# A change to a kernel

A Trainium2 kernel in raw Bass. Each change is traced through the code before it is run; then its result is given, and at the end why.

## The inputs

From the reference program:

~~~python
D_MODEL = 1024
BATCH = 1
SEQ = 512
DEPTH = 2
DEC_BATCH = 8
DEC_SEQ = 16
PAST_LEN = 256
CHUNK = 64
N_EVEN = (DEPTH + 1) // 2
N_ODD = DEPTH // 2
RMS_EPS = 1e-6
LN_EPS = 1e-5
CONF_DIM = 512
CONF_WIDTH = 31
SSD_HEADS = 8
SSD_HEAD_DIM = 64
SSD_DIM = SSD_HEADS * SSD_HEAD_DIM
SSD_STATE = 128
SSD_GROUPS = 2
SSD_CONV = 4
SSD_XBC = SSD_DIM + 2 * SSD_GROUPS * SSD_STATE
SSD_CHUNK = CHUNK
EV_PROJ = 2 * CONF_DIM + SSD_DIM + SSD_XBC + SSD_HEADS
EV_MIX = CONF_DIM + SSD_DIM
SC_DIM = 512
SC_WIDTH = 3
FOX_HEADS = 8
FOX_HEAD_DIM = 64
FOX_DIM = FOX_HEADS * FOX_HEAD_DIM
Q_BLOCK = 128
OD_PROJ = 3 * SC_DIM + 3 * FOX_DIM + FOX_HEADS
OD_MIX = SC_DIM + FOX_DIM
MEM_TOKENS = 256
MEM_HEADS = 4
MEM_HEAD_DIM = 128
MEM_DIM = MEM_HEADS * MEM_HEAD_DIM
FFN_DIM = -(-8 * D_MODEL // (3 * 256)) * 256
kernel_name = 'hybrid_stream_encoder_step'
~~~

The reference program's inputs, by name, type and shape:

~~~text
x_prompt: float32 [1, 512, 1024]
x_sample: float32 [8, 16, 1024]
state_conf_conv: float32 [1, 8, 30, 512]
state_ssd_conv: float32 [1, 8, 3, 1024]
state_ssd: float32 [1, 8, 8, 64, 128]
state_sconv: float32 [1, 8, 2, 512]
cache_fox_k: float32 [1, 8, 256, 8, 64]
cache_fox_v: float32 [1, 8, 256, 8, 64]
cache_fox_logf: float32 [1, 8, 256, 8]
cache_mem_k: float32 [2, 8, 256, 4, 128]
cache_mem_v: float32 [2, 8, 256, 4, 128]
mem_prompt: float32 [1, 256, 1024]
norm_mix_g: float32 [2, 1024]
norm_cross_g: float32 [2, 1024]
norm_mem_g: float32 [2, 1024]
norm_ffn_g: float32 [2, 1024]
ev_w_in: float32 [1, 1024, 2568]
ev_w_out: float32 [1, 1024, 1024]
conf_dw_w: float32 [1, 31, 512]
conf_dw_b: float32 [1, 512]
conf_ln_g: float32 [1, 512]
conf_ln_b: float32 [1, 512]
ssd_conv_w: float32 [1, 4, 1024]
ssd_conv_b: float32 [1, 1024]
ssd_dt_bias: float32 [1, 8]
ssd_a_log: float32 [1, 8]
ssd_d: float32 [1, 8]
ssd_norm_g: float32 [1, 512]
od_w_in: float32 [1, 1024, 3080]
od_w_out: float32 [1, 1024, 1024]
sconv_w: float32 [1, 3, 512]
fox_q_norm_g: float32 [1, 64]
fox_k_norm_g: float32 [1, 64]
fox_f_bias: float32 [1, 8]
xa_wq: float32 [2, 1024, 512]
xa_wk: float32 [2, 1024, 512]
xa_wv: float32 [2, 1024, 512]
xa_wo: float32 [2, 512, 1024]
xa_q_norm_g: float32 [2, 128]
xa_k_norm_g: float32 [2, 128]
ffn_w1: float32 [2, 1024, 2816]
ffn_w3: float32 [2, 1024, 2816]
ffn_w2: float32 [2, 2816, 1024]
~~~

## The kernel

This version passes the check below. Parts that the changes do not touch are left out, as marked.

~~~python
from contextlib import ExitStack
import numpy as np
import concourse.bass as bass
from concourse import mybir
F32 = mybir.dt.float32
F32R = mybir.dt.float32r
BF16 = mybir.dt.bfloat16
ALU = mybir.AluOpType
ACT = mybir.ActivationFunctionType
AX_X = mybir.AxisListType.X
P = 128
D = 1024
KD = D // P
SEQ, REQ, STEP = 512, 8, 16
NS = REQ * STEP
T = SEQ + NS
# ... lines 17 to 21 left out
CONF, CW = 512, 31
XBC, XW = 1024, 4
SC, SW = 512, 3
NH = 8
HD = 64
MH, MT = 4, 256
# ... lines 28 to 30 left out
XBC_ROW = XPROMPT + REQ * XREQ
SPROMPT, SREQ = SW - 1 + SEQ, SW - 1 + STEP
SC_ROW = SPROMPT + REQ * SREQ
NCH = T // P
NSEG = SEQ // P + REQ
KALL = PAST + STEP
NEG = -1e30
RING = 4
WCH = 2048
LAYERS = 2
# ... lines 41 to 44 left out
for _n, _w in (("ident", P), ("ones", P), ("half", P), ("identb", P // 2), ("cmaskb", P // 2), ("lmaskb", P // 2),
               ("smaskb", P // 2), ("selb", 2 * P), ("hotb", NH), ("d8", NH), ("nd16", P), ("odd", 2),
               ("r16", P), ("m16", STEP)):
# ... lines 48 to 64 stand in the diff
TILE0 = {k: v[0] for k, v in TILE.items() if k != "_"}
APPLIED, NORM, _a, _m = {}, [], 0, 0
for _n, _c in ([("mem", 16), ("mix0", 8)] + [(f"mk{l}.{j}", 0) for l in range(2) for j in range(4)]
# ... lines 68 to 71 left out
    _a, _m = _a + _c, _m + (_c == 0)
# ... lines 73 to 84 stand in the diff
    CHUNKS.extend(("w_" + name, i, width, ends(i)) for i in range(count))
def _pairs(tile):
    return lambda i: TILE0[tile] + 2 * i + 2
def _cross_ffn(l):
    _chunks("q" + l, 2, WCH, _pairs("q" + l))
    _chunks("wo" + l, 4, 4 * 256, _pairs("wo" + l))
    for half in "ab":
        for name in ("up" + l + half, "down" + l + half):
            PIECE0[name] = PIECE0["_"]
# ... lines 94 to 105 stand in the diff
for _n, _c in (("cgu", 4), ("gb", 2), ("fqk", 4)):
    PIECE0[_n] = PIECE0["_"]
    PIECE0["_"] += 2 * _c
# ... lines 109 to 114 stand in the diff
    FOX.insert(_at, ("run", _p, 0))
# ... lines 116 to 123 left out
NX = 10
SCALE_X = 128 ** -0.5
QUARTERS = [(e, hp) for e in range(2) for hp in range(2)]
def build(nc, dram):
    ctx = ExitStack()
    with ctx:
        def sb(name, shape):
            return ctx.enter_context(nc.sbuf_tensor(name, shape, F32))
        def sem(name):
            return ctx.enter_context(nc.semaphore(name))
        const = sb("const", [P, CONST["_"]])
        par = sb("par", [P, PAR["_"]])
        def cst(name, rows=P):
            o, n = CONST[name]
            return const[0:rows, o:o + n]
        def cstb(name, rows=P):
            return cst(name, rows).bitcast(BF16)
        def pr(name, i=0, rows=P):
            o = PAR[name][0] + i
            return par[0:rows, o:o + 1]
# ... lines 144 to 146 left out
        sq = work[:, 0:2, :]
        rstd = sb("rstd", [P, 2, T])
        tmp = work[:, 2:4, :]
        mkT = sb("mkT", [P, LAYERS, MH, MT])
        mv = sb("mv", [P, LAYERS, 2, 512])
        small = sb("small", [P, 8])
        hot = ctx.enter_context(nc.sbuf_tensor("hot", [P, 2 * NH + 1 + P], F32R))
        csb = ctx.enter_context(nc.sbuf_tensor("cs_parts", [P, T], BF16))
        stats = sb("stats", [P, 2, 8])
        csend = sb("csend", [NH, NSEG])
        cdiag = sb("cdiag", [NH, NSEG, NH])
        decay = sb("decay", [P, NSEG, NH])
        toks = sb("toks", [P, 2, NCH, NH])
# ... lines 160 to 193 left out
        aglu = r(4, CONF_ROW)
        xbcp = r(KD, XBC_ROW)
        scan_room = r.at
        zs = r(4, T)
        memx = arena[:, scan_room:scan_room + KD * MT].rearrange("p (k m) -> p k m", k=KD)
        acc = r(4, T)
        xbcc = r(KD, T)
        xbcc_at = r.at - KD * T
        memh = arena[:, xbcc_at:xbcc_at + LAYERS * KD * MT].rearrange("p (l k m) -> p l k m", l=LAYERS, k=KD)
        hT = r(512)
# ... lines 204 to 209 stand in the diff
        Pm = [r(NH, P)]
# ... lines 211 to 224 left out
        cgu = front[:, CGU_AT:HS1_AT].rearrange("p (j s) -> p j s", j=4)
        r = Region(HS1_AT - KD * T + 2 * KD * T + 4 * KD * P)
# ... lines 227 to 233 stand in the diff
        kc = [r(2, 4, PAST)]
# ... lines 235 to 249 left out
        wf = work[:, :, :].rearrange("p a b -> p (a b)")
# ... lines 251 to 256 left out
        G = [ctx.enter_context(nc.psum_tensor(f"G{i}", [P, 1024], F32)) for i in range(2)]
        S = ctx.enter_context(nc.psum_tensor("S", [P, 2, 512], F32))
        Q = ctx.enter_context(nc.psum_tensor("Q", [P, 2, 512], F32))
        QF = Q[:, :, :].rearrange("p a b -> p (a b)")
# ... lines 261 to 270 left out
        ones_in, const_in, par_in, mem_in, pads_in = map(
            sem, ("ones_in", "const_in", "par_in", "mem_in", "pads_in"))
        x_in = [sem(f"x_in{i}") for i in range(KD // 2)]
        chunk_in = [sem(f"chunk_in{i}") for i in range(RING)]
        tile_done = sem("tile_done")
        read = [sem(f"read{i}") for i in range(2)]
# ... lines 277 to 280 left out
        sq_ready, sq_used = sem("sq_ready"), sem("sq_used")
        added = sem("added")
        stat_read, rstd_ready = sem("stat_read"), sem("rstd_ready")
        applied = sem("applied")
# ... lines 285 to 291 stand in the diff
            sem, ("scan_x", "scan_b", "scan_l", "scan_e", "scan_y", "scan_s", "scan_run"))
        btok_ready, lm_ready, ee_ready, run_off = map(sem, ("btok_ready", "lm_ready", "ee_ready", "run_off"))
# ... lines 294 to 304 left out
        values_in = [sem(f"values_in{i}") for i in range(2)]
        xcache_in = [sem(f"xcache_in{i}") for i in range(4)]
        sc_out = sem("sc_out")
# ... lines 308 to 314 stand in the diff
            eng.wait_ge(tile_done, n + 1)
        def read_wait(eng, n):
            eng.wait_ge(read[n % 2], n // 2 + 1)
# ... lines 318 to 382 left out
                    c += 1
# ... lines 384 to 392 stand in the diff
            for j in range(4):
                pool.dma_start(aglu[:, j, CPROMPT:].rearrange("p (r t) -> p r t", r=REQ)[:, :, 0:CW - 1],
                               dram["conf_state"][:, j]).then_inc(pads_in, 16)
# ... lines 396 to 422 stand in the diff
            read_wait(pool, TILE0["mv1"] + 1)
            store(dram["o_mv"], mv[:, :, :, :])
            pool.wait_ge(state_ready, NCH - 1)
# ... lines 426 to 449 left out
            tile_wait(pool, TILE0["fv"] + NCH - 1)
# ... lines 451 to 471 left out
            tile_wait(pool, TILE0["fqk"] + 7)
# ... lines 473 to 503 left out
        def _(pe):
            nsq, nready, nstat = [0], [0], [0]
            nS, nQ = [0, 0], [0, 0]
            def mm(out, lhsT, rhs, start, stop, **kw):
                return nc.tensor.matmul(out, lhsT, rhs, start=start, stop=stop, **kw)
            def chunk(c):
                pe.wait_ge(chunk_in[c % RING], 16 * (c // RING + 1))
                return c % RING
# ... lines 512 to 518 stand in the diff
                    if normed is not None:
                        pe.wait_ge(applied, normed + k)
                    w = ring[:, wslot, k * cols + col:k * cols + col + P]
                    first, last = k == 0, k == KT - 1
# ... lines 523 to 528 stand in the diff
                    begin(n, before)
# ... lines 530 to 542 left out
            def rows(buf):
                return lambda k: buf[:, k, :]
# ... lines 545 to 567 left out
            def projections(name, tiles, KT, rhs, cols=256, after=None, norm=None):
                normed = APPLIED[norm] - KD + 1 if norm else None
                for n in range(tiles):
                    if n % 2 == 0:
                        s = chunk(CHUNK[name] + n // 2)
                    project(TILE0[name] + n, s, n % 2 * P, KT, rhs, cols=cols, normed=None if n else normed)
                    if after:
                        after(n)
            def residual_stat(norms):
                pe.wait_ge(added, SUM_ADDS * (norms + 1))
# ... lines 578 to 594 stand in the diff
                    mm(out[:, 0:256], lhs(k), ring[:, sa, k * 256:(k + 1) * 256], k == 0, k == KD - 1,
                       skip_group_check=True)
                    m = mm(out[:, 256:512], lhs(k), ring[:, sc, k * 256:(k + 1) * 256], False, k == KD - 1,
                           skip_group_check=True)
# ... lines 599 to 626 stand in the diff
            pe.wait_ge(de_ready, 1)
# ... lines 628 to 639 stand in the diff
                fr = slice(c * P, (c + 1) * P)
# ... lines 641 to 706 left out
            def run_states(step):
# ... lines 708 to 711 left out
                for gr in range(2):
                    for i in range(2):
                        rows = slice(64 * (step // 2) + 32 * i, 64 * (step // 2) + 32 * i + 32)
                        m = mm(S[:, i, gr * 256:(gr + 1) * 256], brun[rows, step % 2, gr * P:(gr + 1) * P],
                               xdte[RUN % 2][rows, gr * 256:(gr + 1) * 256], True, True)
# ... lines 717 to 724 stand in the diff
                    scan_ahead(c + 1)
# ... lines 726 to 754 left out
            for i in range(2, 8):
                if i % 2 == 0:
                    s = chunk(CHUNK["evout"] + i // 2)
                project(n + i, s, i % 2 * P, KD, rows(h))
# ... lines 759 to 765 stand in the diff
                pe.wait_ge(stat_read, nstat[0])
# ... lines 767 to 830 left out
# ... lines 831 to 837 stand in the diff
# ... lines 838 to 844 left out
                    def down(j, i=0, before=None):
                        n, p = t0 + j, i * 4 + (p0 + 2 * j)
                        split_product(n, 0, p, KS, gs, before=before, stop=False)
                        read_wait(pe, t0 - 1)
                        split_product(n, 1, p + 1, HALF - KS, gs, start=KS)
                    with pe.Fori(0, KD // 2) as i:
# ... lines 851 to 862 stand in the diff
# ... lines 863 to 981 left out
        def _(act):
            nsq, nsum, nstat, nself = [0], [0], [0], [0]
            def A(*a, **k):
                return nc.scalar.activation(*a, **k)
            def own(ins):
                ins.then_inc(act_self, 1)
                nself[0] += 1
                act.wait_ge(act_self, nself[0])
            def square(src, width=T):
                if nsq[0] >= 2:
                    act.wait_ge(sq_used, SUMMED[nsq[0] - 2])
                A(sq[:, nsq[0] % 2, 0:width], src, ACT.Square).then_inc(sq_ready, 1)
                nsq[0] += 1
            def sums(tiles):
                nsum[0] += tiles
                act.wait_ge(sq_used, nsum[0])
                m = nstat[0]
                if m >= 2:
                    by_pool, count = NORM[m - 2]
                    act.wait_ge(mk_applied if by_pool else applied, count)
                nstat[0] += 1
                return rstd[:, m % 2, :]
            def inv_std(tiles, scale, eps=0, width=T):
                r = sums(tiles)[:, 0:width]
                A(r, QF[:, 0:width], ACT.Ln, scale=scale, bias=small[:, eps:eps + 1]).then_inc(stat_read, 1)
                act.wait_ge(stat_read, nstat[0])
                A(r, r, ACT.Exp, scale=-0.5).then_inc(rstd_ready, 1)
            def log_exp_table():
                nc.scalar.preload_act_table_set("natural_log_exp_and_others")
            def residual_inv_std(tiles):
                inv_std(tiles, 1.0 / D)
            def evacuate(dst, n, func=ACT.Copy, width=T, out=G):
                tile_wait(act, n)
                A(dst, out[n % 2][:, 0:width], func).then_inc(read[n % 2], 1)
# ... lines 1016 to 1025 left out
            def high_part(name, u, s, done, count, i=0):
# ... lines 1027 to 1029 left out
                act.wait_ge(done, count)
# ... lines 1031 to 1037 stand in the diff
                    act.wait_ge(added, SUM_ADDS * norms + max(1, j - 2))
                    A(sq[:, nsq[0] % 2, :], x[:, j, :], ACT.Square).then_inc(sq_ready, 1)
                    nsq[0] += 1
            def residual_squares(norms, name, after=None):
                for j in range(KD):
                    residual_square(norms, TILE0[name] + j, j)
                    if after:
                        after(j)
                residual_inv_std(2)
# ... lines 1047 to 1049 left out
            for k in range(KD):
                square(memx[:, k, :], MT)
# ... lines 1052 to 1110 stand in the diff
                fr = slice(c * P, (c + 1) * P)
                act.wait_ge(gated, c + 1)
                A(work[:, :, fr], h[:, 4:8, fr], ACT.Square).then_inc(gn_squared, 1)
# ... lines 1114 to 1143 left out
            def cross_and_ffn(l):
# ... lines 1145 to 1163 left out
                for it in range(NX + 2):
                    if it < NX:
# ... lines 1166 to 1172 stand in the diff
                    A(hs[:, 0, k, :], raw_tile(k), ACT.Copy).then_inc(h_hi, 1)
# ... lines 1174 to 1177 left out
                for half in "ab":
# ... lines 1179 to 1194 left out
                    for j in range(KD):
                        nxt = (down, j + 1) if j < KD - 1 else (f"up{l}b", 0)
                        if j < KD - 1 or half == "a":
# ... lines 1198 to 1205 stand in the diff
                act.wait_ge(applied, APPLIED["mix1"] - KD + k + 1)
                A(hs1[:, 0, k, :], h[:, k, :], ACT.Copy).then_inc(h1_hi, 1)
            t0 = TILE0["cgu"]
            def high_part1(q):
                if q < len(PIECES1):
                    high_part(*PIECES1[q], tile_done, t0 + max(0, q - 1))
# ... lines 1212 to 1222 stand in the diff
                evacuate(tmp[:, j % 2, :], t0 + 2 * j, out=GF)
# ... lines 1224 to 1247 left out
            for it in range(NFOX + 2):
                if it < NFOX:
# ... lines 1250 to 1256 stand in the diff
            v = nc.vector
            nself, nnorm, nadd = [0], [0], [0]
            def own(ins):
                ins.then_inc(dve_self, 1)
                nself[0] += 1
                dve.wait_ge(dve_self, nself[0])
# ... lines 1263 to 1280 left out
            def add_square(name, j):
                if j < 2:
                    return
                m = nnorm[0]
# ... lines 1285 to 1291 stand in the diff
                    v.tensor_tensor(total, total, sq[:, (j - 1) % 2, :], ALU.add).then_inc(added, 1)
                nadd[0] += 1
# ... lines 1294 to 1306 left out
            norm([(memh[:, l, k, :], memx[:, k, :]) for l in range(2) for k in range(KD)],
# ... lines 1308 to 1313 stand in the diff
                n = TILE0["dt"]
                tile_wait(dve, n)
                v.tensor_scalar(dtb[:, 1, :], G[n % 2][0:NH, 0:T], pr("dtb", 0, NH), None, ALU.add)\
                    .then_inc(read[n % 2], 1)
                read_wait(dve, n)
                v.scalar_tensor_tensor(out=dtb[:, 2, :], in0=dtb[:, 1, :], scalar=-1.0, in1=dtb[:, 1, :],
                                       op0=ALU.mult, op1=ALU.max).then_inc(dt_abs, 1)
            def subtract_mean():
                m = nnorm[0]
                dve.wait_ge(rstd_ready, m + 1)
                for k in range(4):
                    v.tensor_tensor(acc[:, k, :], acc[:, k, :], rstd[:, m % 2, :], ALU.subtract)\
                        .then_inc(applied, 1)
                nnorm[0] += 1
            taps_done = [0]
            def conv_taps(count):
                for at in range(taps_done[0], taps_done[0] + count):
                    j, w, i = at // (2 * CW), at % (2 * CW) // 2, at % 2
                    out = (acc[:, j, 0:SEQ], runs(acc[:, j, SEQ:T]))[i]
                    src = padded(aglu, j, 0, CPROMPT, CREQ, w)[i]
                    tap = pr("cw", j * CW + w)
                    if w == 0:
                        ins = v.tensor_scalar(out, src, tap, pr("cb", j), ALU.mult, ALU.add)
                    else:
                        dve.wait_ge(conv, at - 1)
                        ins = v.scalar_tensor_tensor(out=out, in0=src, scalar=tap, in1=out,
                                                     op0=ALU.mult, op1=ALU.add)
                    ins.then_inc(conv, 1)
                taps_done[0] += count
            dve.wait_ge(pads_in, 16 * 12)
            dve.wait_ge(small_ready, 3)
            for j in range(4):
# ... lines 1346 to 1349 left out
                v.tensor_tensor(a, tmp[:, j % 2, 0:SEQ], G[(n + 1) % 2][:, 0:SEQ], ALU.mult)
# ... lines 1351 to 1363 stand in the diff
                for w in range(XW):
                    for i in range(2):
                        src = padded(xbcp, j, 0, XPROMPT, XREQ, w)[i]
                        if w == 0:
                            ins = v.tensor_scalar(out[i], src, pr("xw", j * XW), pr("xb", j), ALU.mult, ALU.add)
                        else:
                            dve.wait_ge(xconv, done - 1)
                            ins = v.scalar_tensor_tensor(out=out[i], in0=src, scalar=pr("xw", j * XW + w),
# ... lines 1372 to 1417 stand in the diff
            four = lambda ap: ap.rearrange("p (j l) -> p j l", j=4)
            def scan_inputs(c):
# ... lines 1420 to 1427 left out
                for gr in range(2):
                    dve.wait_ge(lm_ready, 2 * c + gr + 1)
                    ins = v.tensor_tensor(Pm[b][:, 4 * gr:4 * gr + 4, :], Lm[:, 4 * gr:4 * gr + 4, :],
# ... lines 1431 to 1457 left out
                ins = v.tensor_scalar(skip[:, j, :], cst("ident"), pr("dskip", j), None, ALU.mult)
# ... lines 1459 to 1597 left out
            v.tensor_scalar(fl, G[n % 2][0:NH, 0:T], pr("fb", 0, NH), None, ALU.add).then_inc(read[n % 2], 1)
# ... lines 1599 to 1736 left out
def _weights(w, width=256):
# ... lines 1738 to 1762 left out
    hot = rows8 == eight
# ... lines 1764 to 1774 left out
    par = np.zeros((P, PAR["_"]), f32)
# ... lines 1776 to 1849 left out
    dram = {k[3:]: nc.dram_tensor(k, v.shape, F32, kind="ExternalInput").ap() for k, v in arrays.items()}
    for k, s in out_shapes.items():
        dram[k] = nc.dram_tensor(k, s, F32, kind="ExternalOutput").ap()
# ... lines 1853 to 1859 left out
    fv = r["o_fv"].transpose(1, 0, 2).reshape(T, NH, HD)
# ... lines 1861 to 1874 left out
~~~

## The check

Each version is built for the chip and then run in the instruction-level simulator with its race detector on. The run must end, and the outputs must be finite and agree with the reference within bounds. A version can fail by a data race, a semaphore race, a deadlock, NaN or inf, wrong values, a read of memory that it has not written, or a refusal by the build. The simulator fills memory that was never written with NaN and refuses most reads of bytes that still belong to an earlier tile.

## Change 1, to the kernel above

~~~diff
--- before.py
+++ after.py
@@ -48,17 +48,17 @@
     _place(CONST, _n, _w)
 EARLY = 2 * P
 PAR = {}
-for _n, _w in (("mix0", KD), ("mix1", KD), ("cross0", KD), ("cross1", KD), ("mem0", KD), ("mem1", KD),
+for _n, _w in (("wdt", KD * NH), ("wf", KD * NH), ("mix0", KD), ("mix1", KD), ("cross0", KD), ("cross1", KD), ("mem0", KD), ("mem1", KD),
                ("ffn0", KD), ("ffn1", KD), ("cw", 4 * CW), ("cb", 4), ("lng", 4), ("lnb", 4),
                ("xw", KD * XW), ("xb", KD), ("gn", 4), ("sw", 4 * SW), ("fq", 1), ("fk", 1),
                ("xq0", 1), ("xq1", 1), ("xk0", 1), ("xk1", 1), ("dskip", 4),
-               ("dtb", 1), ("alog", 1), ("fb", 1), ("wdt", KD * NH), ("wf", KD * NH)):
+               ("dtb", 1), ("alog", 1), ("fb", 1)):
     _place(PAR, _n, _w)
 TILE = {}
-for _n, _c in (("mk0", 4), ("mv0", 2), ("mk1", 4), ("mv1", 2), ("glu", 8), ("xbc", 8), ("dt", 1), ("z", 4),
-               ("tok", 2), ("evout", 8),
+for _n, _c in (("mk0", 4), ("mv0", 2), ("glu", 8), ("dtp", 1), ("mk1", 4), ("dt", 1), ("mv1", 2), ("xbc", 8),
+               ("za", 2), ("tok", 1), ("zb", 2), ("evout", 8),
                ("q0", 4), ("xo0", 10), ("xt0", 2), ("wo0", 8), ("up0a", KH), ("down0a", 8), ("up0b", KH), ("down0b", 8),
-               ("f", 1), ("fv", NCH), ("cgu", 8), ("gb", 4), ("fqk", 8),
+               ("fp", 1), ("fv", NCH), ("f", 1), ("cgu", 8), ("gb", 4), ("fqk", 8),
                ("odout", 8),
                ("q1", 4), ("xo1", 10), ("xt1", 2), ("wo1", 8), ("up1a", KH), ("down1a", 8), ("up1b", KH), ("down1b", 8)):
     _place(TILE, _n, _c)
@@ -73,12 +73,12 @@
     APPLIED[_n] = _a
     NORM.append((_c == 0, _m if _c == 0 else _a))
 SUMMED, _s = [], 0
-for _squares, _sums in ([(8, 8)] * 2 + [(1, 1)] * 8 + [(0, 4), (4, 4), (0, 2), (0, 2), (8, 2)] + [(1, 1)] * 4
+for _squares, _sums in ([(8, 8), (8, 2)] + [(1, 1)] * 8 + [(0, 1), (4, 1), (0, 2), (0, 2), (8, 2)] + [(1, 1)] * 4
                         + [(8, 2)] * 2 + [(1, 1)] * 8 + [(8, 2)] + [(1, 1)] * 4 + [(8, 2)]):
     SUMMED += [_s + max(1, k + 1 - _squares + _sums) for k in range(_squares)]
     _s += _sums
 SUM_ADDS = KD - 2
-SQUARE0 = {"evout": 28, "wo0": 40, "down0b": 48, "odout": 64, "wo1": 76}
+SQUARE0 = {"x": 8, "evout": 28, "wo0": 40, "down0b": 48, "odout": 64, "wo1": 76}
 CHUNKS, CHUNK, PIECE0 = [], {}, {"_": 0}
 def _chunks(name, count, width, ends):
     CHUNK[name] = len(CHUNKS)
@@ -94,12 +94,14 @@
             count, width = (HALF, WCH) if name[0] == "u" else (KD, HALF * P)
             PIECE0["_"] += 2 * count
             _chunks(name, count, width, lambda i: -(PIECE0[name] + 2 * i + 2))
-for _l in "01":
-    _chunks("mk" + _l, 2, WCH, _pairs("mk" + _l))
-    _chunks("mv" + _l, 2, WCH, lambda i, t="mv" + _l: TILE0[t] + 2)
+def _memory(l):
+    _chunks("mk" + l, 2, WCH, _pairs("mk" + l))
+    _chunks("mv" + l, 2, WCH, lambda i: TILE0["mv" + l] + 2)
+_memory("0")
 _chunks("glu", 4, WCH, _pairs("glu"))
+_memory("1")
 _chunks("xbc", 4, WCH, _pairs("xbc"))
-_chunks("z", 2, WCH, _pairs("z"))
+_chunks("z", 2, WCH, lambda i: TILE0["z" + "ab"[i]] + 2)
 _chunks("evout", 4, WCH, _pairs("evout"))
 _cross_ffn("0")
 _chunks("fv", 2, WCH, lambda i: TILE0["fv"] + NCH)
@@ -109,6 +111,10 @@
     _chunks(_n, _c, WCH, lambda i, p=PIECE0[_n]: -(p + 2 * i + 2))
 _chunks("odout", 4, WCH, _pairs("odout"))
 _cross_ffn("1")
+def xbc_tile(j):
+    return TILE0["xbc"] + j
+def z_tile(j):
+    return TILE0["z" + "ab"[j // 2]] + j % 2
 FQK = [0, 4, 1, 5, 2, 6, 3, 7]
 FOX = [("prompt", j, qt) for j in range(NH // 2) for qt in range(4)]
 for _p, _at in enumerate((6, 10, 14, 17)):
@@ -204,6 +210,7 @@
         xdt, xdte, btok = [r(512)], [r(512)], [r(256)]
         dt_rows = r(4, T)
         dtb = dt_rows[0:NH]
+        dt_parts = dt_rows[:, 3, :]
         r = Region()
         h0T = r(REQ, 512)
         Lm = r(NH, P)
@@ -227,7 +234,8 @@
         fqk = r(8, T)
         fv = r(NCH, 512)
         fl = r(T, rows=NH)
-        fx = r(T, rows=NH)
+        f_parts = r(T)
+        fx = f_parts[0:NH]
         fcp = mv[0:NH, 0, 0, :]
         split_end = HS1_AT + KD * T + 4 * KD * P
         r = Region(HS1_AT - KD * T)
@@ -285,7 +293,7 @@
         mk_applied, pool_self = sem("mk_applied"), sem("pool_self")
         small_ready, outs = sem("small_ready"), sem("outs")
         conv, xconv, xbc_done = sem("conv"), sem("xconv"), sem("xbc_done")
-        mixed = sem("mixed")
+        mixed, conv_added, h_free, early_outs = map(sem, ("mixed", "conv_added", "h_free", "early_outs"))
         dt_abs, dt_log, cs_ready, de_ready = map(sem, ("dt_abs", "dt_log", "cs_ready", "de_ready"))
         state_in, gated, gn_squared = map(sem, ("state_in", "gated", "gn_squared"))
         scan_x, scan_b, scan_l, scan_e, scan_y, scan_s, scan_run = map(
@@ -308,7 +316,7 @@
         sc_in, flog_in, f_abs, f_log, f_ready, gbc = map(
             sem, ("sc_in", "flog_in", "f_abs", "f_log", "f_ready", "gbc"))
         block = ctx.enter_context(nc.Block())
-        CONV_OUTS = 8 + 16
+        EARLY_OUTS, CONV_OUTS = 8 + 2, 14
         SCAN_OUTS = CONV_OUTS + 2 + 2
         ODD_OUTS = SCAN_OUTS + 3
         def tile_wait(eng, n):
@@ -384,9 +392,9 @@
         @block.gpsimd
         def _(pool):
             stores = [0]
-            def store(dst, src):
-                pool.dma_start(dst, src).then_inc(outs, 16)
-                stores[0] += 1
+            def store(dst, src, early=False):
+                pool.dma_start(dst, src).then_inc(early_outs if early else outs, 16)
+                stores[0] += not early
             def stores_landed():
                 pool.wait_ge(outs, 16 * stores[0])
             pool.wait_ge(x_in[-1], 16)
@@ -396,27 +404,32 @@
             for j in range(KD):
                 pool.dma_start(xbcp[:, j, XPROMPT:].rearrange("p (r t) -> p r t", r=REQ)[:, :, 0:XW - 1],
                                dram["xbc_state"][:, j]).then_inc(pads_in, 16)
-            for i in range(LAYERS * MH):
-                key = mkT[:, i // MH, i % MH, :]
-                pool.wait_ge(rstd_ready, i + 3)
-                nc.gpsimd.tensor_tensor(key, key, rstd[:, i % 2, 0:MT], ALU.mult).then_inc(pool_self, 1)
-                pool.wait_ge(pool_self, i + 1)
-                nc.gpsimd.tensor_scalar(key, key, pr(f"xk{i // MH}"), 1.0, ALU.mult, ALU.mult)\
-                    .then_inc(mk_applied, 1)
+            def memory_keys(l):
+                for i in range(l * MH, (l + 1) * MH):
+                    key = mkT[:, l, i % MH, :]
+                    pool.wait_ge(rstd_ready, i + 3)
+                    nc.gpsimd.tensor_tensor(key, key, rstd[:, i % 2, 0:MT], ALU.mult).then_inc(pool_self, 1)
+                    pool.wait_ge(pool_self, i + 1)
+                    nc.gpsimd.tensor_scalar(key, key, pr(f"xk{l}"), 1.0, ALU.mult, ALU.mult)\
+                        .then_inc(mk_applied, 1)
+            memory_keys(0)
             pool.wait_ge(pads_in, 16 * 12)
             for j in range(4):
                 read_wait(pool, TILE0["glu"] + 2 * j + 1)
-                store(dram["o_conf_p"][:, j], aglu[:, j, SEQ:SEQ + CW - 1])
+                store(dram["o_conf_p"][:, j], aglu[:, j, SEQ:SEQ + CW - 1], early=True)
                 store(dram["o_conf_s"][:, j], aglu[:, j, CPROMPT:].rearrange(
-                    "p (r t) -> p r t", r=REQ)[:, :, STEP:])
+                    "p (r t) -> p r t", r=REQ)[:, :, STEP:], early=True)
+            memory_keys(1)
             for j in range(KD):
-                read_wait(pool, TILE0["xbc"] + j)
-                store(dram["o_xbc_p"][:, j], xbcp[:, j, SEQ:SEQ + XW - 1])
+                if j == 6:
+                    pool.wait_ge(early_outs, 16 * EARLY_OUTS)
+                    pool.wait_ge(conv, 8 * CW)
+                    pool.wait_ge(xbc_done, 1)
+                    pool.dma_start(h0T, dram["ssd_state"]).then_inc(state_in, 16)
+                read_wait(pool, xbc_tile(j))
+                store(dram["o_xbc_p"][:, j], xbcp[:, j, SEQ:SEQ + XW - 1], early=j == 0)
                 store(dram["o_xbc_s"][:, j], xbcp[:, j, XPROMPT:].rearrange(
-                    "p (r t) -> p r t", r=REQ)[:, :, STEP:])
-            stores_landed()
-            pool.wait_ge(xbc_done, KD)
-            pool.dma_start(h0T, dram["ssd_state"]).then_inc(state_in, 16)
+                    "p (r t) -> p r t", r=REQ)[:, :, STEP:], early=j == 0)
             pool.wait_ge(mk_applied, LAYERS * MH)
             store(dram["o_mk"], mkT[:, :, :, :])
             read_wait(pool, TILE0["mv1"])
@@ -512,7 +525,7 @@
             def begin(n, before=None):
                 pe.wait_ge(read[n % 2], n // 2 if before is None else before)
                 return G[n % 2]
-            def project(n, wslot, col, KT, rhs, cols=256, width=T, normed=None):
+            def project(n, wslot, col, KT, rhs, cols=256, width=T, normed=None, halfway=None):
                 out = begin(n)
                 wide = min(512, width)
                 for k in range(KT):
@@ -523,6 +536,8 @@
                     m = mm(out[:, 0:wide], w, rhs(k)[:, 0:wide], first, last)
                     if width > 512:
                         m = mm(out[:, 512:width], w, rhs(k)[:, 512:width], first, last)
+                    if halfway is not None and k == KT // 2 - 1:
+                        m.then_inc(halfway, 1)
                 m.then_inc(tile_done, 1)
             def split_product(n, slot, p, KT, rhs, weights=ws, before=None, normed=None, start=0, stop=True):
                 if start == 0:
@@ -578,17 +593,23 @@
                 nready[0] += KD - 1
                 stat(0, 2, ones, src=rstd[:, nstat[0] % 2, :])
                 stat(1, 2, ones)
-            def narrow(name, wname, normed=None):
-                out = begin(TILE0[name])
+            def narrow(n, wname, normed=None):
+                out = begin(n)
                 pe.wait_ge(par_in, 16)
-                o = PAR[wname][0]
                 for k in range(KD):
                     if normed is not None:
                         pe.wait_ge(applied, normed + k)
-                    w = par[:, o + k * NH:o + (k + 1) * NH]
-                    mm(out[0:NH, 0:512], w, h[:, k, 0:512], k == 0, k == KD - 1)
-                    m = mm(out[0:NH, 512:T], w, h[:, k, 512:T], k == 0, k == KD - 1)
+                    q, o = k % 4, PAR[wname][0] + k * NH
+                    rows, w = slice(32 * q, 32 * q + 32), par[:, o:o + 32]
+                    mm(out[rows, 0:512], w, h[:, k, 0:512], k < 4, k >= 4, tile_position=(0, 32 * q))
+                    m = mm(out[rows, 512:T], w, h[:, k, 512:T], k < 4, k >= 4, tile_position=(0, 32 * q))
                 m.then_inc(tile_done, 1)
+            def narrow_sum(n, n_parts, parts):
+                out = begin(n)
+                read_wait(pe, n_parts)
+                pe.wait_ge(const_in, 16)
+                mm(out[0:NH, 0:512], cst("d8"), parts[:, 0:512], True, True)
+                mm(out[0:NH, 512:T], cst("d8"), parts[:, 512:T], True, True).then_inc(tile_done, 1)
             def frame_major(n, lhs, sa, sc):
                 out = begin(n)
                 for k in range(KD):
@@ -599,28 +620,37 @@
                 m.then_inc(tile_done, 1)
             for k in range(KD):
                 stat(k, KD, ones, MT)
-            for l in range(LAYERS):
+            def memory_keys(l):
                 for n in range(4):
                     if n % 2 == 0:
                         s = chunk(CHUNK[f"mk{l}"] + n // 2)
-                    project(TILE0[f"mk{l}"] + n, s, n % 2 * P, KD, lambda k, l=l: memh[:, l, k, :], width=MT,
+                    project(TILE0[f"mk{l}"] + n, s, n % 2 * P, KD, lambda k: memh[:, l, k, :], width=MT,
                             normed=APPLIED["mem"] - (2 - l) * KD + 1 if n == 0 else None)
                     if l == 0 and n == 1:
-                        for k in range(KD):
-                            stat(k, KD, ones)
+                        residual_stat(0)
                     if n:
                         stat(0, 1, ones, MT)
                 stat(0, 1, ones, MT)
+            def memory_values(l):
                 sa, sc = chunk(CHUNK[f"mv{l}"]), chunk(CHUNK[f"mv{l}"] + 1)
                 for m2 in range(2):
                     frame_major(TILE0[f"mv{l}"] + m2, lambda k: memh[:, l, k, m2 * P:(m2 + 1) * P], sa, sc)
+            def conv_stat(adds):
+                pe.wait_ge(conv_added, adds)
+                stat(0, 1, ones, src=rstd[:, nstat[0] % 2, :])
+            memory_keys(0)
+            memory_values(0)
             projections("glu", 8, KD, rows(h), norm="mix0")
-            projections("xbc", 8, KD, rows(h))
-            narrow("dt", "wdt")
-            pe.wait_ge(conv, 8 * CW)
-            for k in range(4):
-                stat(k, 4, ones, src=acc[:, k, :])
-            projections("z", 4, KD, rows(h), after=lambda n: n == 2 and [stat(k, 4, ones) for k in range(4)])
+            narrow(TILE0["dtp"], "wdt")
+            memory_keys(1)
+            narrow_sum(TILE0["dt"], TILE0["dtp"], dt_parts)
+            memory_values(1)
+            projections("xbc", 8, KD, rows(h), after=lambda n: n == 5 and conv_stat(3))
+            s = chunk(CHUNK["z"])
+            for n in range(2):
+                project(z_tile(n), s, n % 2 * P, KD, rows(h))
+            nready[0] += 4
+            conv_stat(6)
             n = TILE0["tok"]
             out = begin(n)
             pe.wait_ge(const_in, 16)
@@ -628,12 +658,12 @@
             for v in range(2):
                 for c in range(NCH):
                     at = (v * NCH + c) * NH
-                    m = nc.tensor.transpose(out[:, at:at + NH], dtb[:, 1 + v, c * P:(c + 1) * P],
-                                            ident[0:NH, 0:NH])
-            m.then_inc(tile_done, 1)
-            out = begin(n + 1)
-            mm(out[:, 0:NSEG * NH], ones[0:NH, :], cdiag[:, :, :].rearrange("p a b -> p (a b)"), True, True)\
+                    nc.tensor.transpose(out[:, at:at + NH], dtb[:, 1 + v, c * P:(c + 1) * P], ident[0:NH, 0:NH])
+            mm(out[:, 512:512 + NSEG * NH], ones[0:NH, :], cdiag[:, :, :].rearrange("p a b -> p (a b)"), True, True)\
                 .then_inc(tile_done, 1)
+            s = chunk(CHUNK["z"] + 1)
+            for n in range(2, 4):
+                project(z_tile(n), s, n % 2 * P, KD, rows(h), halfway=h_free if n == 3 else None)
             RUN, CSK = NCH - 1, 64 + NH
             hotb, selb = cstb("hotb", CSK), cstb("selb", CSK)
             def scan_ahead(c):
@@ -717,8 +747,8 @@
                 m.then_inc(run_state, 1)
             pe.wait_ge(stat_read, nstat[0])
             pe.wait_ge(xbc_done, KD)
-            read_wait(pe, TILE0["tok"])
-            read_wait(pe, TILE0["tok"] + 1)
+            read_wait(pe, z_tile(2))
+            read_wait(pe, z_tile(3))
             scan_ahead(0)
             for c in range(NCH):
                 if c + 1 < NCH:
@@ -759,7 +789,7 @@
                 if i < 6:
                     run_states(i - 2)
             def cross_and_ffn(l):
-                residual_stat(3 * l)
+                residual_stat(3 * l + 1)
                 projections(f"q{l}", 4, KD, rows(h), norm=f"cross{l}", after=lambda n: n and stat(0, 1, ones))
                 stat(0, 1, ones)
                 pe.wait_ge(applied, APPLIED[f"q{l}.3"])
@@ -831,7 +861,7 @@
                 read_wait(pe, TILE0[f"xt{l}"])
                 read_wait(pe, TILE0[f"xt{l}"] + 1)
                 projections(f"wo{l}", 8, 4, rows(xo))
-                residual_stat(3 * l + 1)
+                residual_stat(3 * l + 2)
                 for half in "ab":
                     t0, p0 = TILE0[f"up{l}{half}"], PIECE0[f"up{l}{half}"]
                     first = APPLIED[f"ffn{l}"] - KD + 1 if half == "a" else None
@@ -851,12 +881,13 @@
                         for j in range(2):
                             down(j, i, before=i + (t0 + j) // 2)
                 if l == 0:
-                    residual_stat(2)
+                    residual_stat(3)
             cross_and_ffn(0)
-            narrow("f", "wf", APPLIED["mix1"] - KD + 1)
+            narrow(TILE0["fp"], "wf", APPLIED["mix1"] - KD + 1)
             sa, sc = chunk(CHUNK["fv"]), chunk(CHUNK["fv"] + 1)
             for c in range(NCH):
                 frame_major(TILE0["fv"] + c, lambda k: h[:, k, c * P:(c + 1) * P], sa, sc)
+            narrow_sum(TILE0["f"], TILE0["fp"], f_parts)
             pe.wait_ge(h1_split, KD)
             t0, p0 = TILE0["cgu"], PIECE0["cgu"]
             with pe.Fori(0, 6) as i:
@@ -1031,7 +1062,8 @@
                 src, hi, _ = piece(name, u, s)
                 A(hi, src, ACT.Copy).then_inc(high, 1)
             def residual_square(norms, n, j):
-                read_wait(act, n)
+                if n is not None:
+                    read_wait(act, n)
                 if j < 2:
                     square(x[:, j, :])
                 else:
@@ -1052,59 +1084,81 @@
             inv_std(KD, 1.0 / D, width=MT)
             for k in range(KD):
                 act.wait_ge(x_in[k // 2], 16)
-                square(x[:, k, :])
-            residual_inv_std(KD)
-            for l in range(LAYERS):
+                residual_square(0, None, k)
+            residual_inv_std(2)
+            def memory(l):
                 head_norms(lambda j: mkT[:, l, j, :], TILE0[f"mk{l}"], 4, 1.0 / P, MT)
                 for m2 in range(2):
                     evacuate(mv[:, l, m2, :], TILE0[f"mv{l}"] + m2, width=512)
+            memory(0)
             t0 = TILE0["glu"]
             for j in range(4):
                 if j >= 2:
                     read_wait(act, t0 + 2 * (j - 2) + 1)
                 evacuate(tmp[:, j % 2, :], t0 + 2 * j, ACT.Sigmoid)
             act.wait_ge(par_in, 16)
-            for j in range(KD):
-                n = TILE0["xbc"] + j
+            evacuate(dt_parts, TILE0["dtp"])
+            log_exp_table()
+            memory(1)
+            def xbc_rows(j):
+                n = xbc_tile(j)
                 tile_wait(act, n)
                 a, b = padded(xbcp, j, XW - 1, XPROMPT, XREQ, XW - 1)
                 A(a, G[n % 2][:, 0:SEQ], ACT.Copy)
                 A(b, runs(G[n % 2][:, SEQ:T]), ACT.Copy).then_inc(read[n % 2], 1)
-            act.wait_ge(applied, APPLIED["mem"])
-            for j in range(KD):
+            def xbc_silu(j):
                 act.wait_ge(xconv, 2 * XW * (j + 1))
                 A(xbcc[:, j, :], tmp[:, j % 2, :], ACT.Silu).then_inc(xbc_done, 1)
-                if j == 1:
-                    r = sums(4)
-                    A(r, QF[:, 0:T], ACT.Copy).then_inc(stat_read, 1)
-                    act.wait_ge(stat_read, nstat[0])
-                    A(r, r, ACT.Copy, scale=1.0 / CONF).then_inc(rstd_ready, 1)
-                if j == 3:
-                    evacuate(zs[:, 0, :], TILE0["z"], ACT.Silu)
-                    log_exp_table()
-                    act.wait_ge(dt_abs, 1)
-                    own(A(dtb[:, 2, :], dtb[:, 2, :], ACT.Exp, scale=-1.0))
-                    A(small[0:NH, 3:4], pr("alog", 0, NH), ACT.Exp)
-                    A(dtb[:, 2, :], dtb[:, 2, :], ACT.Ln, bias=small[0:NH, 2:3]).then_inc(dt_log, 1)
-                if j == 5:
-                    evacuate(zs[:, 1, :], TILE0["z"] + 1, ACT.Silu)
+            def z_gate(j):
+                evacuate(zs[:, j, :], z_tile(j), ACT.Silu)
+            act.wait_ge(dt_abs, 1)
+            own(A(dtb[:, 2, :], dtb[:, 2, :], ACT.Exp, scale=-1.0))
+            A(small[0:NH, 3:4], pr("alog", 0, NH), ACT.Exp)
+            A(dtb[:, 2, :], dtb[:, 2, :], ACT.Ln, bias=small[0:NH, 2:3]).then_inc(dt_log, 1)
+            act.wait_ge(applied, APPLIED["mem"])
+            for j in range(6):
+                xbc_rows(j)
+            for j in range(2):
+                xbc_silu(j)
+            r = sums(1)
+            A(r, QF[:, 0:T], ACT.Copy).then_inc(stat_read, 1)
+            act.wait_ge(stat_read, nstat[0])
+            A(r, r, ACT.Copy, scale=1.0 / CONF).then_inc(rstd_ready, 1)
+            xbc_silu(2)
+            xbc_rows(6)
             act.wait_ge(applied, APPLIED["mean"])
             for k in range(4):
-                square(acc[:, k, :])
-            for j in range(2, 4):
-                evacuate(zs[:, j, :], TILE0["z"] + j, ACT.Silu)
+                if k < 2:
+                    square(acc[:, k, :])
+                else:
+                    act.wait_ge(conv_added, 3 + 1)
+                    A(sq[:, nsq[0] % 2, :], acc[:, k, :], ACT.Square).then_inc(sq_ready, 1)
+                    nsq[0] += 1
+            xbc_silu(3)
+            xbc_rows(7)
+            z_gate(0)
+            xbc_silu(4)
+            z_gate(1)
+            xbc_silu(5)
             log_exp_table()
-            inv_std(4, 1.0 / CONF, eps=1)
             act.wait_ge(cs_ready, 1)
             A(dtb[:, 2, :], dtb[:, 2, :], ACT.Exp, scale=-1.0).then_inc(de_ready, 1)
-            n = TILE0["tok"] + 1
+            inv_std(1, 1.0 / CONF, eps=1)
+            n = TILE0["tok"]
             tile_wait(act, n)
-            A(decay[:, :, :].rearrange("p a b -> p (a b)"), G[n % 2][:, 0:NSEG * NH], ACT.Exp)\
+            A(toks[:, :, :, :].rearrange("p a b c -> p (a b c)"), G[n % 2][:, 0:2 * NCH * NH], ACT.Copy)
+            A(decay[:, :, :].rearrange("p a b -> p (a b)"), G[n % 2][:, 512:512 + NSEG * NH], ACT.Exp)\
                 .then_inc(read[n % 2], 1)
-            act.wait_ge(applied, APPLIED["var"])
+            for j in range(6, KD):
+                xbc_silu(j)
+            z_gate(2)
+            act.wait_ge(h_free, 1)
             for k in range(4):
+                act.wait_ge(applied, APPLIED["var"] - 3 + k)
                 A(h[:, k, :], acc[:, k, :], ACT.Silu, scale=pr("lng", k), bias=pr("lnb", k)).then_inc(mixed, 1)
+            z_gate(3)
             log_exp_table()
+            act.wait_ge(early_outs, 16 * EARLY_OUTS)
             act.wait_ge(outs, 16 * CONV_OUTS)
             RUN = NCH - 1
             def chunk_squares(c):
@@ -1166,7 +1220,7 @@
                         exps(it)
                     if it >= 2:
                         turned(it - 2)
-                residual_squares(3 * l + 1, f"wo{l}", lambda j: j == 5 and [
+                residual_squares(3 * l + 2, f"wo{l}", lambda j: j == 5 and [
                     high_part(f"up{l}a", 0, s, tile_done, TILE0[f"wo{l}"] + 1) for s in range(2)])
                 for k in range(KD):
                     act.wait_ge(h_raw, KD * l + k + 1)
@@ -1198,8 +1252,8 @@
                             high_part(*nxt, 0, half_used, KD * (2 * l + (half == "b")) + j + 1)
                             high_part(*nxt, 1, tile_done, TILE0[down] + j + 1)
                         if l == 0 and half == "b":
-                            residual_square(2, TILE0[down] + j, j)
-            residual_squares(0, "evout")
+                            residual_square(3, TILE0[down] + j, j)
+            residual_squares(1, "evout")
             cross_and_ffn(0)
             residual_inv_std(2)
             for k in range(KD):
@@ -1212,11 +1266,12 @@
             for q in range(2):
                 name, u, s = PIECES1[q]
                 high_part(name, u, s, tile_done, TILE0["down0b"] + KD)
+            evacuate(f_parts, TILE0["fp"])
+            for c in range(NCH):
+                evacuate(fv[:, c, :], TILE0["fv"] + c, width=512)
             act.wait_ge(f_abs, 1)
             own(A(fx, fx, ACT.Exp, scale=-1.0))
             A(fx, fx, ACT.Ln, bias=small[0:NH, 2:3]).then_inc(f_log, 1)
-            for c in range(NCH):
-                evacuate(fv[:, c, :], TILE0["fv"] + c, width=512)
             for j in range(4):
                 if j >= 2:
                     read_wait(act, t0 + 2 * (j - 2) + 1)
@@ -1250,7 +1305,7 @@
                     fox_exps(it)
                 if it >= 2:
                     fox_turned(it - 2)
-            residual_squares(3, "odout")
+            residual_squares(4, "odout")
             cross_and_ffn(1)
         @block.vector
         def _(dve):
@@ -1285,7 +1340,8 @@
                 total = rstd[:, m % 2, :]
                 dve.wait_ge(sq_ready, SQUARE0[name] + j)
                 if j == 2:
-                    dve.wait_ge(applied, NORM[m - 2][1])
+                    if m >= 2:
+                        dve.wait_ge(applied, NORM[m - 2][1])
                     v.tensor_tensor(total, sq[:, 0, :], sq[:, 1, :], ALU.add).then_inc(added, 1)
                 else:
                     dve.wait_ge(added, nadd[0])
@@ -1308,6 +1364,8 @@
                  lambda i: pr(f"mem{i // KD}", i % KD), MT)
             for i in range(KD // 2):
                 dve.wait_ge(x_in[i], 16)
+            for j in range(KD):
+                add_square("x", j)
             norm_x("mix0")
             nnorm[0] += 8
             def step_sizes():
@@ -1351,13 +1409,57 @@
                 v.tensor_tensor(b, runs(tmp[:, j % 2, SEQ:T]), runs(G[(n + 1) % 2][:, SEQ:T]), ALU.mult)\
                     .then_inc(read[(n + 1) % 2], 1)
                 read_wait(dve, n + 1)
-                conv_taps(36 if j < 3 else 8 * CW - 3 * 36)
+                conv_taps(32 if j < 3 else 44)
+            step_sizes()
+            conv_taps(8 * CW - taps_done[0])
+            def conv_sum(first, ready, part):
+                m = nnorm[0]
+                total = rstd[:, m % 2, :]
+                dve.wait_ge(mk_applied, NORM[m - 2][1])
+                for k in range(1, 4):
+                    ready(k)
+                    if k > 1:
+                        dve.wait_ge(conv_added, first + k - 1)
+                    v.tensor_tensor(total, part(0) if k == 1 else total, part(k), ALU.add).then_inc(conv_added, 1)
+            conv_sum(0, lambda k: dve.wait_ge(conv, 8 * CW), lambda k: acc[:, k, :])
+            one = cst("ones", NH)[:, 0:1]
+            def decay_sums():
+                dve.wait_ge(ones_in, 16)
+                dve.wait_ge(const_in, 16)
+                v.tensor_copy(hot[:, 0:NH], cst("d8"))
+                v.tensor_scalar(hot[:, NH:2 * NH], cst("d8"), -1.0, None, ALU.mult)
+                v.tensor_copy(hot[:, 2 * NH:2 * NH + 1], cst("ones")[:, 0:1])
+                v.tensor_copy(hot[:, 2 * NH + 1:2 * NH + 1 + P], cst("nd16"))
+                dve.wait_ge(dt_log, 1)
+                own(v.scalar_tensor_tensor(out=dtb[:, 1, :], in0=dtb[:, 1, :], scalar=0.0, in1=dtb[:, 2, :],
+                                           op0=ALU.max, op1=ALU.add))
+                own(v.tensor_scalar(dtb[:, 0, :], dtb[:, 1, :], small[0:NH, 3:4], -1.0, ALU.mult, ALU.mult))
+                segments = [(c * P, P) for c in range(4)] + [(SEQ + q * STEP, STEP) for q in range(REQ)]
+                for at, w in segments:
+                    ins = v.tensor_tensor_scan(out=dtb[:, 3, at:at + w], data0=one.broadcast_to([NH, w]), data1=dtb[:, 0, at:at + w],
+                                               initial=0.0, op0=ALU.mult, op1=ALU.add)
+                own(ins)
+                own(v.tensor_copy(csb[0:NH, :], dtb[:, 3, :]))
+                own(v.tensor_tensor(dt_rows[32:32 + NH, 0, :], dtb[:, 3, :], csb[0:NH, :], ALU.subtract))
+                own(v.tensor_copy(csb[32:32 + NH, :], dt_rows[32:32 + NH, 0, :]))
+                v.tensor_tensor(csb[64:64 + NH, :], dt_rows[32:32 + NH, 0, :], csb[32:32 + NH, :], ALU.subtract)
+                v.tensor_copy(csend[:, 0:4], dtb[:, 3, P - 1:SEQ:P])
+                own(v.tensor_copy(csend[:, 4:NSEG], dtb[:, 3, SEQ + STEP - 1:T:STEP]))
+                v.tensor_tensor(cdiag[:, :, :], csend[:, :].unsqueeze(2).broadcast_to([NH, NSEG, NH]),
+                                cst("d8", NH).unsqueeze(1).broadcast_to([NH, NSEG, NH]), ALU.mult)
+                for at, w, s0, ns in ((0, P, 0, 4), (SEQ, STEP, 4, REQ)):
+                    seg = lambda row: dtb[:, row, at:at + w * ns].rearrange("p (s t) -> p s t", s=ns)
+                    ins = v.tensor_tensor(seg(2), seg(3), csend[:, s0:s0 + ns].unsqueeze(2).broadcast_to([NH, ns, w]),
+                                          ALU.subtract)
+                ins.then_inc(cs_ready, 1)
             done = 0
             for j in range(KD):
+                if j == 3:
+                    subtract_mean()
                 if j == 4:
-                    step_sizes()
-                    subtract_mean()
-                read_wait(dve, TILE0["xbc"] + j)
+                    decay_sums()
+                    conv_sum(3, lambda k: dve.wait_ge(sq_ready, 24 + k + 1), lambda k: sq[:, k % 2, :])
+                read_wait(dve, xbc_tile(j))
                 if j >= 2:
                     dve.wait_ge(xbc_done, j - 1)
                 out = (tmp[:, j % 2, 0:SEQ], runs(tmp[:, j % 2, SEQ:T]))
@@ -1372,46 +1474,13 @@
                                                          in1=out[i], op0=ALU.mult, op1=ALU.add)
                         ins.then_inc(xconv, 1)
                         done += 1
-            dve.wait_ge(ones_in, 16)
-            dve.wait_ge(const_in, 16)
-            v.tensor_copy(hot[:, 0:NH], cst("d8"))
-            v.tensor_scalar(hot[:, NH:2 * NH], cst("d8"), -1.0, None, ALU.mult)
-            v.tensor_copy(hot[:, 2 * NH:2 * NH + 1], cst("ones")[:, 0:1])
-            v.tensor_copy(hot[:, 2 * NH + 1:2 * NH + 1 + P], cst("nd16"))
-            dve.wait_ge(dt_log, 1)
-            own(v.scalar_tensor_tensor(out=dtb[:, 1, :], in0=dtb[:, 1, :], scalar=0.0, in1=dtb[:, 2, :],
-                                       op0=ALU.max, op1=ALU.add))
-            own(v.tensor_scalar(dtb[:, 0, :], dtb[:, 1, :], small[0:NH, 3:4], -1.0, ALU.mult, ALU.mult))
-            segments = [(c * P, P) for c in range(4)] + [(SEQ + q * STEP, STEP) for q in range(REQ)]
-            one = cst("ones", NH)[:, 0:1]
-            for at, w in segments:
-                ins = v.tensor_tensor_scan(out=dtb[:, 3, at:at + w], data0=one.broadcast_to([NH, w]), data1=dtb[:, 0, at:at + w],
-                                           initial=0.0, op0=ALU.mult, op1=ALU.add)
-            own(ins)
-            own(v.tensor_copy(csb[0:NH, :], dtb[:, 3, :]))
-            own(v.tensor_tensor(dt_rows[32:32 + NH, 0, :], dtb[:, 3, :], csb[0:NH, :], ALU.subtract))
-            own(v.tensor_copy(csb[32:32 + NH, :], dt_rows[32:32 + NH, 0, :]))
-            v.tensor_tensor(csb[64:64 + NH, :], dt_rows[32:32 + NH, 0, :], csb[32:32 + NH, :], ALU.subtract)
-            v.tensor_copy(csend[:, 0:4], dtb[:, 3, P - 1:SEQ:P])
-            own(v.tensor_copy(csend[:, 4:NSEG], dtb[:, 3, SEQ + STEP - 1:T:STEP]))
-            v.tensor_tensor(cdiag[:, :, :], csend[:, :].unsqueeze(2).broadcast_to([NH, NSEG, NH]),
-                            cst("d8", NH).unsqueeze(1).broadcast_to([NH, NSEG, NH]), ALU.mult)
-            for at, w, s0, ns in ((0, P, 0, 4), (SEQ, STEP, 4, REQ)):
-                seg = lambda row: dtb[:, row, at:at + w * ns].rearrange("p (s t) -> p s t", s=ns)
-                ins = v.tensor_tensor(seg(2), seg(3), csend[:, s0:s0 + ns].unsqueeze(2).broadcast_to([NH, ns, w]),
-                                      ALU.subtract)
-            ins.then_inc(cs_ready, 1)
-            n = TILE0["tok"]
-            tile_wait(dve, n)
-            v.tensor_copy(toks[:, :, :, :].rearrange("p a b c -> p (a b c)"), G[n % 2][:, 0:2 * NCH * NH])\
-                .then_inc(read[n % 2], 1)
             m = nnorm[0]
             dve.wait_ge(rstd_ready, m + 1)
             for k in range(4):
                 v.tensor_tensor(acc[:, k, :], acc[:, k, :], rstd[:, m % 2, :], ALU.mult).then_inc(applied, 1)
             nnorm[0] += 1
-            read_wait(dve, n)
-            read_wait(dve, n + 1)
+            read_wait(dve, TILE0["tok"])
+            dve.wait_ge(early_outs, 16 * EARLY_OUTS)
             dve.wait_ge(outs, 16 * CONV_OUTS)
             RUN = NCH - 1
             heads = lambda ap: ap.rearrange("p (h d) -> p h d", d=HD)
~~~

### Trace

1. Hunks in order.
   - PAR moves `wdt`/`wf` first. TILE and CHUNKS are reordered, and SUMMED and SQUARE0 are changed.
   - `dt_parts` and `f_parts` (128 rows) are added, along with semaphores `conv_added`, `h_free`, `early_outs`. `CONV_OUTS` becomes 14 and `EARLY_OUTS` 10.
   - Pool: stores are split over `early_outs`/`outs`, `h0T` loads at j == 6, and `stores_landed()` goes.
   - PE: column-tiled `narrow`, `narrow_sum`, x statistics by `residual_stat(0)`, `conv_stat`, one `tok` tile, `halfway`.
   - ACT and DVE follow the new order, with `conv_sum` and `decay_sums`.

2. Tile numbers: mk0 0-3, mv0 4-5, glu 6-13, dtp 14, mk1 15-18, dt 19, mv1 20-21, xbc 22-29, za 30-31, tok 32, zb 33-34, evout 35. The old sum before evout was also 35. PE issues in this same order. The later `fp` adds one tile, so cgu and everything after change parity. `begin` and `read_wait` take n % 2 and n // 2, which absorbs that. The definition of `GF` is left out.

3. Chunks: mk0 0-1, mv0 2-3, glu 4-7, mk1 8-9, mv1 10-11, xbc 12-15, z 16-17. PE takes them in that order. The ends for z are 32 and 35, which are the counts after za and after zb. No slot waits on a tile that needs that same slot.

4. `narrow`: is the 32-wide weight slice in bounds? wdt at k = 7 covers columns 56-87, which runs into wf (64-127). wf at k = 7 covers 120-151, which runs into the norms. All are par bytes, covered by `par_in`. q = k % 4 writes rows 32q..32q+31, and k < 4 starts each quadrant once. The Trainium skill's PSUM page says first_mm clears only the bank and quadrants written, so the four open groups do not clear each other. `out[:, 512:T]` is the second bank. All 128 rows are written before `evacuate(dt_parts, ...)`.

5. `narrow_sum` multiplies by `cst("d8")`. It gives the right sum only if d8 is hot at p % 32 == h. Rows 8-31 of each group hold other weights' products. The table's construction is left out past `hot = rows8 == eight`, so this stays open. No fault is read into it.

6. x statistics: the mem squares use numbers 0-7 and x uses 8-15. DVE at j = 2 waits for `sq_ready` 10; at j = 7 it waits for 15. ACT at j = 4 waits for `added` 2, so square 2 is consumed before its slot is rewritten. The total goes to rstd[1], since m = 1 and mem had rstd[0]. PE has nstat = 1 and reads the same slot after `added` 6.

7. Convolution mean: DVE nnorm is 1 + 1 + 8 = 10, giving slot 0. The wait is `mk_applied` 7, the key norm that last used slot 0. `conv_added` reaches 3, then PE's `conv_stat(3)` runs after xbc tile 5. Variance: m = 11, slot 1, `mk_applied` 8. Squares are 24-27. k = 1 waits for 26, k = 2 for 27, k = 3 for 28. ACT rewrites slots only after `conv_added` 4. That chain closes with no missing count.

8. Could the new order deadlock? mv1 tile 21 needs DVE to read dt tile 19. DVE gets there after glu and 140 taps, needing sigmoids already issued. ACT then waits for `dt_abs`, from the same step. ACT `xbc_rows(0..5)` needs tiles up to 27, and PE has issued those before `conv_stat(3)`. `xbc_silu(1)` precedes ACT's `sums(1)`, and DVE reaches `subtract_mean` at j == 3 after three convolutions. `z_gate(0)` frees tile 32. No cycle appears in these lines.

9. `xbcc` covers `memh`, which mk1/mv1 now read later. ACT writes `xbcc` only after `memory(1)` has waited for tiles through mv1 (21), so PE's reads are over. h: `h_free` sits on the last k = 3 matmul of z tile 3, and matmuls complete in order. Chunks 0-3 of h are free then.

10. `h0T` is 8 * 512 = 4096 columns. aglu is 4 * (542 + 8 * 46) = 3640, so if the region starts with aglu, 456 columns of xbcp row 0 are covered. The pool waits for `early_outs` 160 (eight conf stores and two of xbc j = 0), `conv` 248 and `xbc_done` 1. Those ten stores are the only increments of `early_outs`, so this wait is exact.

11. The `outs` count: xbc j = 1..7 gives 7 * 2 = 14 stores, so `CONV_OUTS` = 14 matches in number. Which other increments can reach it before the waiters pass? In the old pool code, `stores_landed()` stood between the xbc stores and `store(dram["o_mk"], ...)`. It is removed. The lines are now the last xbc store, then `pool.wait_ge(mk_applied, LAYERS * MH)`, then `store(dram["o_mk"], ...)`, which also increments `outs`.

12. Does `mk_applied` 8 hold back o_mk? The pool itself raised it in `memory_keys(1)`, before the xbc stores, so it is already true. `o_mv` follows after `read_wait` on mv1, also long true. `state_ready` comes only after both. Nothing requires ACT or DVE to have passed `wait_ge(outs, 16 * CONV_OUTS)` first.

13. So up to sixteen stores can be in flight on `outs` while ACT and DVE wait for 224. The Trainium skill's DMA page states that each engine adds its own +1, that completion is not FIFO, and that with two DMAs sharing a semaphore a later one's early completions can fill the count. Example: the j = 7 store has 15 of 16 and o_mk has given 1, so the total is 224. The wait is met with one xbc store still reading. ACT and DVE then write scan buffers such as `Lm`, from a region restarted at 0, so they can fall over xbcp rows. `early_outs` does not cover rows 1-7.

14. Remaining places. The tok tile puts 80 columns in the first bank and 96 from 512, and one increment follows the last instruction. Its `cdiag` input is ordered through `de_ready`. `fx` shares columns with `f_parts`, but DVE writes it after tile f, which reads the parts. No second definite fault appears.

15. Weighing: the main arithmetic and buffer orders close. The open items are the unseen d8 table and `GF`. The `outs` wait can be met by different sets of increments on any schedule, because the pool wait that separated them is gone. The detector should name this semaphore first, with the possible overwrite as its consequence. The forecast is a semaphore race.

Verdict before the run: it fails with a semaphore race (chance of passing: 14 in 100).

### Result

The version failed with a semaphore race.

~~~text
SemaphoreRace: DVE (I-7947) waits for semaphore $140 outs >= 224, which can be met by Pool (I-441) (incremented it to 16), Pool (I-442) (incremented it to 32), Pool (I-444) (incremented it to 48), Pool (I-445) (incremented it to 64), Pool (I-447) (incremented it to 80), Pool (I-448) (incremented it to 96), Pool (I-450) (incremented it to 112), Pool (I-451) (incremented it to 128), Pool (I-453) (incremented it to 144), Pool (I-454) (incremented it to 160), Pool (I-460) (incremented it to 176), Pool (I-461) (incremented it to 192), Pool (I-463) (incremented it to 208), Pool (I-464) (incremented it to 224) and also by Pool (I-444) (incremented it to 48), Pool (I-445) (incremented it to 64), Pool (I-447) (incremented it to 80), Pool (I-448) (incremented it to 96), Pool (I-450) (incremented it to 112), Pool (I-451) (incremented it to 128), Pool (I-453) (incremented it to 144), Pool (I-454) (i
~~~

## Trying a fix

Steps 11 to 13 found it: the DVE wait on `outs` >= 224 can be met with increments of the `o_mk` store. The printed message is cut before that set ends. A repair can hold `o_mk` behind all fourteen xbc stores, as the removed `stores_landed()` did; the same serves ACT's wait.

~~~diff
--- before.py
+++ after.py
@@ -431,4 +431,5 @@
                 store(dram["o_xbc_s"][:, j], xbcp[:, j, XPROMPT:].rearrange(
                     "p (r t) -> p r t", r=REQ)[:, :, STEP:], early=j == 0)
+            stores_landed()
             pool.wait_ge(mk_applied, LAYERS * MH)
             store(dram["o_mk"], mkT[:, :, :, :])
~~~

At the restored call `stores[0]` is 14, so the pool waits for exactly 224. Every later `outs` increment then follows the increments that ACT and DVE count, which makes both waits unambiguous. No store depends on those engines once issued, so no cycle arises, and the totals for `SCAN_OUTS` stay the same. The risk left is a second fault hidden by the first, such as the unprinted `d8` table or another buffer order. Chance of passing: 82 in 100.

The patched version passed the check.

The pass confirms that the restored wait makes both 224 waits exact; the patched version was not run on a chip. It cures the fault and keeps the early `h0T` load, giving up only the overlap of `o_mk` and `o_mv` with the last xbc stores. The printed part of the other set starts at I-444, without the first two counted stores, and is cut. Only fourteen stores on `outs` precede the restored call, so another set that reaches 224 needs later ones; that these are `o_mk` and `o_mv` is likely, not printed. The call could equally stand after `pool.wait_ge(mk_applied, LAYERS * MH)`.

## Why change 1 failed

The deciding rule is in the Trainium skill's DMA page: completion is not FIFO, each engine posts its own +1, and DMAs in flight on one semaphore can fill each other's count. Before the change, the pool's own wait put every later increment behind the counted ones. A chip could let ACT or DVE write the scan buffers while an xbc store still reads `xbcp`, which would corrupt that output; the full layout is left out.

The trace in hindsight. The forecast was right, and steps 11 to 13 decided it. The example in step 13 holds on recount: 13 * 16 + 15 + 1 = 224.

Step 5 was left open on the unprinted d8 table, and steps 2 and 15 on `GF`. The patched version, which differs only by the restored wait, settles both for the simulator. Step 14's "DVE writes it after tile f" concerns `fx`, whose write is left out, so it rested on unseen code. Steps 10 and 13 placed the scan region over `xbcp` by an assumed start. The patched version showed no second fault.

To carry over. When a wait between two batches of DMA stores on one semaphore is removed, check every other engine's wait on that semaphore: its threshold must be reachable only by the intended stores, even if the count still matches. A later store's increment is safe when it is ordered after that wait, or after the increments that the wait counts.
